# A change to a kernel

A Trainium2 kernel in raw Bass. Each change is traced through the code before it is run; then its result is given, and at the end why.

## The inputs

From the reference program:

~~~python
D_MODEL = 1024
BATCH = 1
SEQ = 512
DEPTH = 1
CONV_WIDTH = 512
CONV_KERNEL = 31
N_HEADS = 8
QK_NOPE_DIM = 64
QK_ROPE_DIM = 32
V_HEAD_DIM = 64
Q_LORA_RANK = 384
KV_LORA_RANK = 256
ROPE_THETA = 10000.0
Q_BLOCK = 128
QK_HEAD_DIM = QK_NOPE_DIM + QK_ROPE_DIM
MLA_WIDTH = N_HEADS * V_HEAD_DIM
D_FF = 2816
FFN_KERNEL = 3
N_BRANCHES = 2
NORM_EPS = 1e-6
IN_SPLITS = (2 * CONV_WIDTH, Q_LORA_RANK, KV_LORA_RANK, QK_ROPE_DIM, N_BRANCHES * D_MODEL)
D_IN = 2 * CONV_WIDTH + Q_LORA_RANK + KV_LORA_RANK + QK_ROPE_DIM + N_BRANCHES * D_MODEL
ATT_HEADS = 8
ATT_HEAD_DIM = 128
KV_LATENT = 256
IDX_HEADS = 8
IDX_DIM = 64
TOPK_MAX = 256
ATT_SCALE = ATT_HEAD_DIM ** -0.5
INDEX_SCALE = (IDX_HEADS ** -0.5) * (IDX_DIM ** -0.5)
DN_HEADS = 8
DN_DK = 128
DN_DV = 128
CONV_WIDTH_2 = 4
CHUNK = 64
N_GROUPS = 4
EXPERTS_PER_GROUP = 8
N_EXPERTS = N_GROUPS * EXPERTS_PER_GROUP
EXPERT_TOPK = 2
EXPERT_FF = 512
MOE_BLOCK = 128
LN_EPS = 1e-5
RMS_EPS = 1e-6
N_IN = sum(COL_SIZES)
def setup_inputs(seed=0):
    out = dict(first_inputs(seed))
    for name, value in second_inputs(seed + 1).items():
        if name != "x":
            out[name + "_2"] = value
    return out
def setup_inputs(seed=0):
    import zlib
    import numpy as np
    out = dict(_drawn_inputs(seed))
    spreads = {}
    factors = {'norm1_g': 4.662,
     'conv_dw_b': 3.056,
     'conv_ln_g': 4.217,
     'conv_ln_b': 4.872,
     'b_conv_out': 3.364,
     'q_norm_g': 8.0,
     'kv_norm_g': 8.0,
     'norm2_g': 3.224,
     'ffn_dw_b': 3.06,
     'b_ada_2': 3.941,
     'kv_norm_g_2': 8.0,
     'dn_norm_g_2': 26.552}
    for name, (base, spread) in spreads.items():
        noise = np.random.default_rng([zlib.crc32(name.encode()), seed]).standard_normal(out[name].shape)
        drawn = base * np.exp(spread * noise) if base else spread * noise
        out[name] = jnp.asarray(drawn.astype(out[name].dtype))
    for name, factor in factors.items():
        out[name] = (out[name] * factor).astype(out[name].dtype)
    return out
~~~

## The kernel

This version passes the check below. Parts that the changes do not touch are left out, as marked.

~~~python
from contextlib import ExitStack
import numpy as np
import concourse.bass as bass
from concourse import mybir
ACT = mybir.ActivationFunctionType
ALU = mybir.AluOpType
AX = mybir.AxisListType
F32 = mybir.dt.float32
I32 = mybir.dt.int32
U32 = mybir.dt.uint32
P = 128
S = 512
TT = S // P
D = 1024
DT = D // P
CW, CK = 512, 31
CT = CW // P
HPAD = CK // 2
H1, NOPE, ROPE, VD = 8, 64, 32, 64
QR, KVR = 384, 256
# ... lines 21 to 25 left out
EPS = 1e-6
# ... lines 27 to 32 left out
        self.emptied = {}
# ... lines 34 to 37 left out
        at = len(self.blocks)
# ... lines 39 to 43 left out
    def job(self, name, i, engine, blocks=None, shared=None):
        n = len(self.jobs)
        self.jobs.append((name, i, engine))
        self.number[name, i] = n
        self.count[engine] += 1
        self.emptied[name, i] = (engine, self.count[engine])
        if blocks is not None:
            at, many = self.weights(blocks), len(blocks)
        elif shared is not None:
            at, many = shared
        else:
            return
        self.first[name, i] = at
        for c in range(at // CHUNK, (at + many - 1) // CHUNK + 1):
            self.last_user[c] = n
def column_blocks(weight, rows, cols):
    return [(weight, k, cols) for k in range(rows // P)]
def span(a, n=P):
    return ("cols", a, n)
# ... lines 63 to 69 left out
def plan_first(p):
    kr = 2 * CW + QR + KVR
    g0 = kr + ROPE
    p.job("ss1", 0, "act")
    for t in range(CT):
        p.job("cgate", t, "act", column_blocks("w_in", D, span(CW + t * P)))
        p.job("cval", t, "dve", column_blocks("w_in", D, span(t * P)))
    for t in range(QR // P):
# ... lines 78 to 85 stand in the diff
        p.job("uq", h, "dve", column_blocks("w_uq", QR, ("rope", base, base + NOPE)))
    for i in range(H1 // 2):
# ... lines 88 to 98 left out
        if i >= 2:
            p.job("pv", i - 2, "dve")
# ... lines 101 to 111 stand in the diff
    p.job("ss2", 0, "act")
    for t in range(FT):
# ... lines 114 to 118 left out
def block_array(inputs, block):
# ... lines 120 to 122 left out
    name, k, cols = block
# ... lines 124 to 142 left out
        for j, at in enumerate((C_WI, C_A, C_B)):
# ... lines 144 to 154 left out
    for i, (w, tiles) in enumerate(((both[:, :D // 2], 4), (both[:, D // 2:], 4), (inputs["w_down_2"][0], 4))):
# ... lines 156 to 166 left out
VECS = {}
def vec_layout():
    at = 0
# ... lines 170 to 175 left out
        VECS[name] = (at, n)
# ... lines 177 to 181 left out
    def put(name, a):
        at, n = VECS[name]
        out[:, at:at + n] = a
# ... lines 185 to 204 left out
class Core:
    def __init__(self, nc, ctx, plan, args):
# ... lines 207 to 209 left out
        self.ps = ctx.enter_context(nc.psum_tensor("banks", [P, BANKS, 512], F32))
        self.ring = self.sb("ring", [P, RING, CHUNK * P])
# ... lines 212 to 218 stand in the diff
        self.route_w = self.sb("route_weights", [P, DT, NG + NE])
        self.route = self.view(RT_, ROUTE)
        rows = nc.dram_tensor("expert_rows", [NB * SLOTS, D], F32, kind="Internal").ap()
# ... lines 222 to 226 left out
    def sb(self, name, shape, dt=F32):
        return self.ctx.enter_context(self.nc.sbuf_tensor(name, shape, dt))
    def sem(self, name):
        if name not in self.sems:
            self.sems[name] = self.ctx.enter_context(self.nc.semaphore(name))
        return self.sems[name]
    def vec(self, name, i=0):
        at = VECS[name][0] + i
        return self.vecs[:, at:at + 1]
    def view(self, at, *shape):
        n = int(np.prod(shape))
        assert at + n <= ARENA, (at, n)
        v = self.arena[:, at:at + n]
        if len(shape) == 2:
            return v.rearrange("p (a b) -> p a b", a=shape[0])
        if len(shape) == 3:
            return v.rearrange("p (a b c) -> p a b c", a=shape[0], b=shape[1])
        return v
    def bank(self, name, i):
        return self.ps[:, self.plan.number[name, i] % BANKS, :]
    def reused(self, name, i):
        return self.plan.number[name, i] >= BANKS
    def bank_free(self, name, i):
        return self.put_away(*self.plan.jobs[self.plan.number[name, i] - BANKS][:2])
    def finished(self, name, i):
        return self.sem("job_done"), self.plan.number[name, i] + 1
    def put_away(self, name, i):
        who, value = self.plan.emptied[name, i]
        return self.sem("emptied_" + who), value
# ... lines 256 to 258 left out
    def weight(self, at, n=1):
        o = at % CHUNK * P
        return self.ring[:, at // CHUNK % RING, o:o + n * P]
    def emptied(self, who, name, i):
        self.given[who] += 1
        assert self.plan.emptied[name, i] == (who, self.given[who]), (name, i, who)
        return self.sem("emptied_" + who)
ARENA = 34936 + 64
X_, H_, BIG_ = 0, 4096, 8192
U_ = BIG_ + FT * S
CV_ = U_ + CT * (S + CK - 1)
C_ = CV_ + CT * S
SQ_ = C_ + 3072
RS_ = SQ_ + 4 * S
TAB_ = RS_ + S
TMP_ = TAB_ + S
O_ = TMP_ + 6 * S
SM_ = O_ + 2048
# ... lines 277 to 279 left out
            sp.wait_ge(c.sem("job_done"), c.plan.last_user[n - RING] + 1)
        sp.dma_start(c.ring[:, n % RING, :], c.args["stream"][n]).then_inc(c.sem(f"weights{n % RING}"), 16)
def first_pe(c, pe):
    x, h = c.view(X_, DT, S), c.view(H_, DT, S)
    qn, kvn = c.view(C_, 3, S), c.view(C_ + 3 * S, 2, S)
    qT, kT, v = c.view(BIG_, H1, S), c.view(BIG_ + 4096, H1, S), c.view(BIG_ + 8192, TT, S)
    sq = c.view(SQ_, 4, S)
    prob, probT = c.view(TMP_, 2, S), c.view(TMP_ + 2 * S, 2, TT, P)
    o, oT = c.view(O_, TT, S), c.view(C_, TT, S)
# ... lines 289 to 312 stand in the diff
    for t in range(CT):
        gemm("cgate", t, lambda k: h[:, k, :], DT)
        gemm("cval", t, lambda k: h[:, k, :], DT)
    for t in range(3):
# ... lines 317 to 328 stand in the diff
    for t in range(TT):
        pe.wait_ge(*c.bank_free("v", t))
        bank = c.bank("v", t)
# ... lines 332 to 335 left out
        m.then_inc(c.sem("job_done"), 1)
# ... lines 337 to 347 left out
                .then_inc(c.sem("job_done"), 1)
# ... lines 349 to 354 left out
            m.then_inc(c.sem("job_done"), 1)
# ... lines 356 to 364 left out
            m.then_inc(c.sem("job_done"), 1)
    for t in range(TT):
        pe.wait_ge(*c.bank_free("ot", t))
        bank = c.bank("ot", t)
# ... lines 369 to 371 left out
        m.then_inc(c.sem("job_done"), 1)
    pe.wait_ge(*c.bank_free("cmean", 0))
    bank = c.bank("cmean", 0)
    pe.wait_ge(c.sem("conv"), CT)
# ... lines 376 to 401 stand in the diff
    qT, kT, v = c.view(BIG_, H1, S), c.view(BIG_ + 4096, H1, S), c.view(BIG_ + 8192, TT, S)
    sq, tmp, rstd = c.view(SQ_, 4, S), c.view(TMP_, 6, S), c.view(RS_, S)
    prob, probT = c.view(TMP_, 2, S), c.view(TMP_ + 2 * S, 2, S)
    o, oT, cv = c.view(O_, TT, S), c.view(C_, TT, S), c.view(CV_, CT, S)
# ... lines 406 to 413 stand in the diff
                a.wait_ge(c.sem("squares_used"), used[0])
            a.activation(sq[:, k % 4, :], source(k), ACT.Square).then_inc(c.sem("squares"), 1)
        used[0] += tiles - 1 - max(tiles - 4, 0)
    def root(name, width, out=None):
        a.wait_ge(*c.finished(name, 0))
        bank = c.bank(name, 0)
        a.activation(rstd if out is None else out, bank, ACT.Sqrt, bias=eps, scale=1.0 / width) \
            .then_inc(c.emptied("act", name, 0), 1)
    a.wait_ge(c.sem("vectors"), 16)
    a.wait_ge(c.sem("constants"), 2)
# ... lines 424 to 429 left out
    for t in range(CT):
        a.wait_ge(*c.finished("cgate", t))
        bank = c.bank("cgate", t)
        if t >= 2:
            a.wait_ge(*c.put_away("cval", t - 2))
        a.activation(tmp[:, t % 2, :], bank, ACT.Sigmoid).then_inc(c.emptied("act", "cgate", t), 1)
    for t in range(3):
        a.wait_ge(*c.finished("qc", t))
        bank = c.bank("qc", t)
# ... lines 439 to 453 stand in the diff
        bank = c.bank("uq", i)
        a.activation(qT[0:NOPE, i, :], bank[0:NOPE], ACT.Copy, scale=(NOPE + ROPE) ** -0.5) \
# ... lines 456 to 458 left out
        bank = c.bank("uk", i)
# ... lines 460 to 463 left out
        bank = c.bank("v", t)
# ... lines 465 to 469 left out
    for i in range(n + 1):
        if i < n:
            a.wait_ge(*c.finished("sc", i))
            bank = c.bank("sc", i)
            a.wait_ge(c.sem("nmax"), i + 1)
            if i >= 2:
                a.wait_ge(*c.finished("pt", i - 2))
            a.activation(prob[:, i % 2, :], bank, ACT.Exp, bias=nmax[:, i % 4:i % 4 + 1],
                         accum_out=rsum[:, i % 4:i % 4 + 1]).then_inc(c.emptied("act", "sc", i), 1)
# ... lines 479 to 487 left out
        bank = c.bank("ot", t)
        a.activation(oT[:, :, t * P:(t + 1) * P], bank.rearrange("p (j q) -> p j q", j=TT), ACT.Copy) \
            .then_inc(c.emptied("act", "ot", t), 1)
    a.wait_ge(*c.finished("cmean", 0))
# ... lines 492 to 515 stand in the diff
        for j, name in enumerate(("fg", "fu")):
# ... lines 517 to 521 left out
            w = VECS["ffn_dw_w"][0] + 3 * f
            a.activation(tmp[:, 2 * (t % 2) + j, :], bank, ACT.Identity, bias=c.vec("ffn_dw_b", f),
# ... lines 524 to 530 stand in the diff
    x, h = c.view(X_, DT, S), c.view(H_, DT, S)
    qc, kvc, kr = c.view(C_, 3, S), c.view(C_ + 3 * S, 2, S), c.view(C_ + 5 * S, S)
    qT = c.view(BIG_, H1, S)
    u, cv = c.view(U_, CT, S + CK - 1), c.view(CV_, CT, S)
    tmp, rstd, tab = c.view(TMP_, 6, S), c.view(RS_, S), c.view(TAB_, S)
# ... lines 536 to 538 left out
    nmax, rsum, rinv = c.view(SM_, 4), c.view(SM_ + 4, 4), c.view(SM_ + 8, 4)
    def rows_times_root(out, source, gain, tiles, name, root):
        for k in range(tiles):
            v.scalar_tensor_tensor(out[:, k, :], source[:, k, :], c.vec(gain, k), root, ALU.mult, ALU.mult) \
                .then_inc(c.sem(name), 1)
    v.wait_ge(c.sem("vectors"), 16)
# ... lines 545 to 571 left out
        bank = c.bank("cval", t)
# ... lines 573 to 590 left out
    def rotate(bank, out, scale):
        v.scalar_tensor_tensor(out[64:96], bank[64:96], scale, tab[64:96], ALU.mult, ALU.mult)
        m = v.scalar_tensor_tensor(tmp[64:96, 5, :], bank[96:P], scale, tab[96:P], ALU.mult, ALU.mult)
        return m
# ... lines 595 to 609 stand in the diff
    rows_times_root(kvc, kvc, "kv_norm_g", 2, "kvn", rstd_kv)
    for i in range(H1):
        v.wait_ge(*c.finished("uq", i))
        bank = c.bank("uq", i)
# ... lines 614 to 625 left out
            v.tensor_reduce(nmax[:, i % 4:i % 4 + 1], bank, AX.X, ALU.max, negate=True).then_inc(c.sem("nmax"), 1)
# ... lines 627 to 658 left out
        bank = c.bank("co", t)
# ... lines 660 to 663 left out
        bank = c.bank("mo", t)
# ... lines 665 to 671 left out
        bank = c.bank("wo", t)
# ... lines 673 to 698 left out
    for t in range(DT):
        v.wait_ge(*c.finished("fd", t))
        bank = c.bank("fd", t)
        v.tensor_tensor(x[:, t, :], x[:, t, :], bank, ALU.add).then_inc(c.emptied("dve", "fd", t), 1)
# ... lines 703 to 708 stand in the diff
    g.wait_ge(c.sem("kr_turned"), 1)
# ... lines 710 to 717 left out
DH = 8
# ... lines 719 to 738 left out
def plan_second(p):
# ... lines 740 to 777 left out
    for t in range(TT):
# ... lines 779 to 800 left out
        for b in (2 * t, 2 * t + 1):
# ... lines 802 to 809 stand in the diff
        p.job("gd", t, "act", column_blocks(w, D, span(C_G + D + t * P)))
# ... lines 811 to 825 left out
QI_, KI_, CK_, MADD_ = B0, B0 + 2048, B0 + 2560, B0 + 3584
QA_, KH_, VH_ = B0 + 5632, B0 + 9728, B0 + 13824
Y_, YT_, PB_ = B0 + 17920, B0 + 19968, B0 + 24064
RS2_ = PB_ + 2048
Q_, K_, V_, BA_ = B0, B0 + 4096, B0 + 8192, B0 + 12288
QE_, ST_, MSK_ = BA_ + 8192, BA_ + 9216, BA_ + 10240
LN_ = Q_
# ... lines 833 to 838 stand in the diff
def sums(c, pe, name, tiles, source, counted, squares, used=True):
    pe.wait_ge(*c.bank_free(name[0], name[1]))
    bank = c.bank(name[0], name[1])
    for k in range(tiles):
        squares[0] += 1
        pe.wait_ge(c.sem(counted), squares[0])
        m = pe.matmul(bank, c.ones[:, :], source(k), start=k == 0, stop=k == tiles - 1)
        m.then_inc(c.sem("job_done") if k == tiles - 1 else c.sem("squares2_used"), 1)
def second_pe(c, pe):
    x, h = c.view(X_, DT, S), c.view(H_, DT, S)
    qi, ki, ck = c.view(QI_, 4, S), c.view(KI_, S), c.view(CK_, 2, S)
    qa, kh, vh = c.view(QA_, HA, S), c.view(KH_, HA, S), c.view(VH_, TT, D)
    y, prob, probT = c.view(Y_, 2, D), c.view(PB_, 2, S), c.view(PB_ + 1024, 2, TT, P)
    sq = c.view(Y_, 4, S)
# ... lines 853 to 870 stand in the diff
        pe.wait_ge(*c.bank_free("sm", t))
        bank = c.bank("sm", t)
        pe.wait_ge(*c.landed(c.plan.first["sm", t]))
# ... lines 874 to 876 left out
        m.then_inc(done, 1)
# ... lines 878 to 882 left out
        t, hd = 1 + i // IH, i % IH
        r = 64 * (hd % 2)
        pe.wait_ge(*c.bank_free("is", i))
        bank = c.bank("is", i)
# ... lines 887 to 897 left out
        bank = c.bank("vh", i)
# ... lines 899 to 904 left out
    for i in range(n + 2):
# ... lines 906 to 921 left out
        if i >= 2:
# ... lines 923 to 932 left out
            if hd == HA - 1:
                for f in range(2):
                    pe.wait_ge(*c.bank_free("y2", 2 * t + f))
# ... lines 936 to 940 left out
                    m.then_inc(done, 1)
# ... lines 942 to 948 stand in the diff
    pe.wait_ge(*c.bank_free("G", 0))
    bank = c.bank("G", 0)
# ... lines 951 to 954 left out
    m.then_inc(done, 1)
    q, k_, v_ = c.view(Q_, DH, S), c.view(K_, DH, S), c.view(V_, DH, S)
    st = c.view(ST_, DH, P)
    def arr(b, i):
        return c.view(BA_ + (b % 2) * 4096 + 512 * i, 4, P)
    def heads(b):
        return range(4 * (b % 2), 4 * (b % 2) + 4)
    def each(name, b, f):
        pe.wait_ge(*c.bank_free(name, b))
        bank = c.bank(name, b)
        for j, hd in enumerate(heads(b)):
            m = f(bank[:, j * P:(j + 1) * P], j, hd)
        m.then_inc(done, 1)
    def mm(out, lhsT, rhs, start=True, stop=True):
        return pe.matmul(out, lhsT, rhs, start=start, stop=stop)
    for t in range(TT):
# ... lines 971 to 983 stand in the diff
            each("la", b, lambda o, j, hd: pe.transpose(o, arr(b, 3)[:, j, :], c.ident[:, :]))
# ... lines 985 to 1003 left out
        for b in pair:
            pe.wait_ge(*c.put_away("w", b))
            if t:
                pe.wait_ge(*c.put_away("st", b - 2))
# ... lines 1008 to 1010 left out
        for b in pair:
# ... lines 1012 to 1031 stand in the diff
        gemm("wo2", t, lambda k: mg[:, k, :], DT)
    pe.wait_ge(*c.bank_free("lmean", 0))
    bank = c.bank("lmean", 0)
# ... lines 1035 to 1037 left out
    m.then_inc(done, 1)
# ... lines 1039 to 1043 left out
        bank = c.bank("rt", t)
# ... lines 1045 to 1052 left out
        bank = c.bank("ht", i)
# ... lines 1054 to 1061 left out
        bank = c.bank("rank", t)
# ... lines 1063 to 1067 left out
    bank = c.bank("total", 0)
# ... lines 1069 to 1074 left out
        bank = c.bank("xt", i)
# ... lines 1076 to 1078 left out
def second_act(c, a):
    x, h = c.view(X_, DT, S), c.view(H_, DT, S)
    qi, ki, ck = c.view(QI_, 4, S), c.view(KI_, S), c.view(CK_, 2, S)
    qa, kh, vh = c.view(QA_, HA, S), c.view(KH_, HA, S), c.view(VH_, TT, D)
    y, yT, prob, probT = c.view(Y_, 2, D), c.view(YT_, DT, S), c.view(PB_, 2, S), c.view(PB_ + 1024, 2, S)
    sq, sqb, relu = c.view(Y_, 4, S), c.view(BA_, 4, S), c.view(PB_, 4, S)
    rstd = c.view(RS2_, S)
    sm = c.small
    sem = c.sem
    def put(name, i, out, func=ACT.Copy, cols=512, **kw):
# ... lines 1089 to 1096 stand in the diff
    for t in range(TT):
        a.wait_ge(*c.finished("sm", t))
        bank = c.bank("sm", t)
        a.activation(tokens(sm, WI_S)[:, t, :], bank[:, 0:8], ACT.Copy, scale=INDEX_SCALE)
        a.activation(tokens(sm, ARAW_S)[:, t, :], bank[:, 8:16], ACT.Copy)
        a.activation(tokens(sm, BETA_S)[:, t, :], bank[:, 16:24], ACT.Sigmoid).then_inc(c.emptied("act", "sm", t), 1)
    for t in range(2):
        a.wait_ge(*c.finished("ck", t))
        bank = c.bank("ck", t)
        a.activation(sq[:, t, :], bank, ACT.Square).then_inc(sem("squares2"), 1)
# ... lines 1107 to 1119 left out
    araw, tmp, tmp2 = sm[:, ARAW_S:ARAW_S + 32], sm[:, TMP_S:TMP_S + 32], sm[:, TMP2_S:TMP2_S + 32]
    a.wait_ge(c.sem("a_abs"), 1)
    a.activation(tmp, tmp, ACT.Exp, scale=-1.0)
    a.drain()
    a.activation(tmp, tmp, ACT.Ln, bias=1.0)
# ... lines 1125 to 1146 left out
    qkv = c.view(Q_, 24, S)
    a.wait_ge(*c.put_away("o2", n - 1))
    for t in range(24):
        a.wait_ge(*c.finished("dc", t))
        bank = c.bank("dc", t)
# ... lines 1152 to 1169 stand in the diff
    a.drain()
    a.activation(sm[:, EG_S:EG_S + 32], sm[:, CUM_S:CUM_S + 32], ACT.Exp)
    a.activation(sm[:, EL_S:EL_S + 32], sm[:, LAST_S:LAST_S + 32], ACT.Exp)
    a.wait_ge(c.sem("g_tail"), 1)
    a.activation(sm[:, ET_S:ET_S + 32], sm[:, ET_S:ET_S + 32], ACT.Exp).then_inc(sem("g_exps"), 1)
    def arr(b, i):
        return c.view(BA_ + (b % 2) * 4096 + 512 * i, S)
    q = c.view(Q_, DH, S)
    for t in range(TT):
# ... lines 1179 to 1190 left out
            put("u", b, arr(b, 3))
        for b in pair:
# ... lines 1193 to 1211 stand in the diff
            a.wait_ge(*c.put_away("ba", t - 2))
        put("ga", t, gate[:, t % 2, :], ACT.Sigmoid)
# ... lines 1214 to 1216 left out
    mean, rs, sql = c.view(LN_ + 2048, S), c.view(LN_ + 2560, S), c.view(LN_, 4, S)
# ... lines 1218 to 1222 left out
        a.activation(sql[:, k % 4, :], x[:, k, :], ACT.Square).then_inc(sem("squares2"), 1)
# ... lines 1224 to 1236 left out
def second_dve(c, v):
    x, h = c.view(X_, DT, S), c.view(H_, DT, S)
    ck, madd = c.view(CK_, 2, S), c.view(MADD_, TT, S)
    y, prob = c.view(Y_, 2, D), c.view(PB_, 2, S)
# ... lines 1241 to 1250 stand in the diff
    v.tensor_tensor(araw, araw, sm[:, DTB_S:DTB_S + 32], ALU.add)
# ... lines 1252 to 1254 left out
    v.tensor_tensor(tmp, tmp, araw, ALU.max).then_inc(sem("a_abs"), 1)
# ... lines 1256 to 1265 left out
        t, hd = 1 + i // IH, i % IH
# ... lines 1267 to 1302 left out
    for i in range(n + 2):
# ... lines 1304 to 1315 left out
        if i >= 2:
# ... lines 1317 to 1325 left out
                v.wait_ge(*c.put_away("y2", 2 * (t - 2) + 1))
# ... lines 1327 to 1341 stand in the diff
        v.wait_ge(c.sem("last_tap"), t + 1)
        w = VECS["conv_w_2"][0] + 4 * t
        for s in (1, 2, 3):
            m = v.scalar_tensor_tensor(qkv[:, t, s:S], bank[:, 0:S - s], c.vecs[:, w + 3 - s:w + 4 - s],
                                       qkv[:, t, s:S], ALU.mult, ALU.add)
# ... lines 1347 to 1359 stand in the diff
    def per_head(table, t, b):
        g0 = 4 * (b % 2)
        return tokens(sm, table)[:, t, g0:g0 + 4].unsqueeze(2).to_broadcast([P, 4, P])
    def wide(bank):
        return bank.rearrange("p (j q) -> p j q", j=4)
    q = c.view(Q_, DH, S)
    st = c.view(ST_, DH, P)
# ... lines 1367 to 1371 left out
    for t in range(TT):
        pair = (2 * t, 2 * t + 1)
        for b in pair:
            g0 = 4 * (b % 2)
            if t:
                v.wait_ge(*c.finished("st", b - 2))
            v.wait_ge(*c.finished("kt", b))
            bank = c.bank("kt", b)
            v.tensor_tensor(arr(b, 0), wide(bank), per_head(KB_S, t, b), ALU.mult)
# ... lines 1381 to 1387 stand in the diff
            v.drain()
            v.tensor_scalar(arr(b, 5), arr(b, 7), 0.0, None, ALU.max)
            v.drain()
            v.tensor_scalar(arr(b, 7), arr(b, 7), 0.0, None, ALU.min).then_inc(sem("decays"), 1)
            v.wait_ge(c.sem("decay_masked"), 2 * b + 1)
# ... lines 1393 to 1400 stand in the diff
            v.tensor_tensor(arr(b, 3), arr(b, 3), c.ident[:, :].unsqueeze(1).to_broadcast([P, 4, P]), ALU.add) \
# ... lines 1402 to 1405 left out
            v.tensor_tensor(arr(b, 4), wide(bank), arr(b, 7), ALU.mult).then_inc(c.emptied("dve", "qk", b), 1)
            v.wait_ge(*c.put_away("gb", b))
            qs = q[:, g0:g0 + 4, t * P:(t + 1) * P]
# ... lines 1409 to 1432 left out
        for b in pair:
            v.wait_ge(*c.finished("st", b))
            bank = c.bank("st", b)
            g0 = 4 * (b % 2)
            for j in range(4):
                el = tokens(sm, EL_S)[:, t, g0 + j:g0 + j + 1]
                m = v.scalar_tensor_tensor(st[:, g0 + j, :], st[:, g0 + j, :], el, bank[:, j * P:(j + 1) * P],
# ... lines 1440 to 1454 stand in the diff
        v.wait_ge(*c.finished("ba", t))
        bank = c.bank("ba", t)
# ... lines 1457 to 1459 left out
        bank = c.bank("bd", t)
# ... lines 1461 to 1467 left out
        bank = c.bank("wo2", t)
        v.scalar_tensor_tensor(x[:, t, :], bank, c.mod[:, 16 + t:17 + t], x[:, t, :], ALU.mult, ALU.add) \
            .then_inc(c.emptied("dve", "wo2", t), 1)
    mean, rs = c.view(LN_ + 2048, S), c.view(LN_ + 2560, S)
# ... lines 1472 to 1483 left out
    for k in range(DT):
        v.tensor_scalar(h[:, k, :], x[:, k, :], c.mod[:, 32 + k:33 + k], c.mod[:, 24 + k:25 + k], ALU.mult, ALU.add) \
# ... lines 1486 to 1491 stand in the diff
    for t in range(1, TT):
# ... lines 1493 to 1538 left out
def modulation(c, v):
# ... lines 1540 to 1542 left out
    for i in range(MOD_TILES):
        v.wait_ge(c.sem(f"ada{i % 4}"), 16 * (i // 4 + 1))
        v.tensor_tensor_reduce(out=product, in0=bufs[:, i % 4, :], in1=row, scale=1.0, scalar=0.0,
                               op0=ALU.mult, op1=ALU.add, accum_out=c.mod[:, i:i + 1]).then_inc(c.sem("ada_used"), 1)
        v.drain()
        yield
    v.wait_ge(c.sem("vectors"), 16)
    at, n = VECS["b_ada_2"]
    v.tensor_tensor(c.mod[:, :], c.mod[:, :], c.vecs[:, at:at + n], ALU.add)
    v.drain()
# ... lines 1553 to 1559 stand in the diff
    a.activation(row, row, ACT.Silu).then_inc(c.sem("condition"), 1)
# ... lines 1561 to 1667 left out
        bank = c.bank("xt", i)
# ... lines 1669 to 1746 left out
def experts_sp(c, sp):
    chunks = len(c.plan.blocks) // CHUNK
    def load(n, part):
        sp.dma_start(expert_place(c, n, part), c.args["experts"][n, part]).then_inc(c.sem(f"expert{part}_{n % 3}"), 16)
    def rows(n):
# ... lines 1752 to 1758 stand in the diff
    sp.wait_ge(*c.put_away("bd", DT - 1))
    load(1, 2)
    sp.wait_ge(*c.finished("ba", DT - 1))
    load(2, 0)
    for i in range(1, RING):
        sp.wait_ge(c.sem("job_done"), c.plan.last_user[chunks - 4 + i] + 1)
# ... lines 1765 to 1924 left out
        a.activation(z, z, ACT.Identity, bias=fin[:, t:t + 1]).then_inc(c.sem("last_centred"), 1)
# ... lines 1926 to 1957 left out
        v.tensor_tensor(z, z, lnb, ALU.add).then_inc(c.sem("finished"), 1)
# ... lines 1959 to 1970 left out
    for at, name in ((LNG_, "ln_g_row"), (LNB_, "ln_b_row")):
        sp.dma_start(c.view(at, D), c.args[name].to_broadcast([P, D])).then_inc(c.sem("norm_rows"), 16)
    for t in range(TT):
        sp.wait_ge(c.sem("finished"), t + 1)
# ... lines 1975 to 1979 left out
    g.memset(c.ones[:, :], 1.0).then_inc(c.sem("constants"), 1)
    g.drain()
    g.affine_select(out=c.ident[:, :], in_=c.ones[:, :], compare_op=ALU.is_equal, fill=0.0, base=0,
                    pattern=[[-1, P]], channel_multiplier=1).then_inc(c.sem("constants"), 1)
# ... lines 1984 to 2022 left out
            sp.dma_start(c.vecs[:, :], args["vecs"]).then_inc(c.sem("vectors"), 16)
# ... lines 2024 to 2061 left out
~~~

## The check

Each version is built for the chip and then run in the instruction-level simulator with its race detector on. The run must end, and the outputs must be finite and agree with the reference within bounds. A version can fail by a data race, a semaphore race, a deadlock, NaN or inf, wrong values, a read of memory that it has not written, or a refusal by the build. The simulator fills memory that was never written with NaN and refuses most reads of bytes that still belong to an earlier tile.

## Change 1, to the kernel above

~~~diff
--- before.py
+++ after.py
@@ -78,8 +78,8 @@
         p.job("qc", t, "act", column_blocks("w_in", D, span(2 * CW + t * P)))
     for t in range(KVR // P):
         p.job("kvc", t, "act", column_blocks("w_in", D, span(2 * CW + QR + t * P)))
+    p.job("ssq", 0, "act")
     p.job("kr", 0, "dve", column_blocks("w_in", D, ("rope", None, kr)))
-    p.job("ssq", 0, "act")
     p.job("sskv", 0, "act")
     for h in range(H1):
         base = h * (NOPE + ROPE)
@@ -101,11 +101,12 @@
     for t in range(TT):
         p.job("ot", t, "act")
     p.job("cmean", 0, "act")
-    p.job("cvar", 0, "act")
     for t in range(DT):
         p.job("g1", t, "act", column_blocks("w_in", D, span(g0 + t * P)))
+        if t == 0:
+            p.job("cvar", 0, "act")
+        p.job("g2", t, "act", column_blocks("w_in", D, span(g0 + D + t * P)))
         p.job("co", t, "dve", column_blocks("w_conv_out", CW, span(t * P)))
-        p.job("g2", t, "act", column_blocks("w_in", D, span(g0 + D + t * P)))
         p.job("mo", t, "dve", column_blocks("w_mla_out", H1 * VD, span(t * P)))
     for t in range(DT):
         p.job("wo", t, "dve", column_blocks("w_out", D, span(t * P)))
@@ -212,7 +213,7 @@
         self.ident = self.sb("ident", [P, P])
         self.ones = self.sb("ones", [P, P])
         self.vecs = self.sb("vecs", [P, NVEC])
-        self.cons = self.sb("cons", [P, 4])
+        self.cons = self.sb("cons", [P, 4 + DT])
         self.arena = self.sb("arena", [P, ARENA])
         self.small = self.sb("small", [P, SMALL])
         self.mod = self.sb("modulation", [P, MOD_TILES])
@@ -289,24 +290,27 @@
     cv, mg, act = c.view(CV_, CT, S), c.view(BIG_, DT, S), c.view(BIG_, FT, S)
     sq_used = c.sem("squares_used")
     squares = [0, 0]
-    def gemm(name, i, rhs, tiles):
+    def gemm(name, i, rhs, tiles, ready=None):
         if c.reused(name, i):
             pe.wait_ge(*c.bank_free(name, i))
         bank, at = c.bank(name, i), c.plan.first[name, i]
         for k in range(tiles):
             if k == 0 or (at + k) % CHUNK == 0:
                 pe.wait_ge(*c.landed(at + k))
+            if ready:
+                pe.wait_ge(c.sem(ready), k + 1)
             m = pe.matmul(bank, c.weight(at + k), rhs(k), start=k == 0, stop=k == tiles - 1)
         m.then_inc(c.sem("job_done"), 1)
-    def column_sums(name, tiles, counted="squares"):
-        if c.reused(name, 0):
+    def column_sum(name, k, tiles):
+        if k == 0 and c.reused(name, 0):
             pe.wait_ge(*c.bank_free(name, 0))
-        bank = c.bank(name, 0)
+        squares[0] += 1
+        pe.wait_ge(c.sem("squares"), squares[0])
+        m = pe.matmul(c.bank(name, 0), c.ones[:, :], sq[:, k % 4, :], start=k == 0, stop=k == tiles - 1)
+        m.then_inc(c.sem("job_done") if k == tiles - 1 else sq_used, 1)
+    def column_sums(name, tiles):
         for k in range(tiles):
-            squares[0] += 1
-            pe.wait_ge(c.sem(counted), squares[0])
-            m = pe.matmul(bank, c.ones[:, :], sq[:, k % 4, :], start=k == 0, stop=k == tiles - 1)
-            m.then_inc(c.sem("job_done") if k == tiles - 1 else sq_used, 1)
+            column_sum(name, k, tiles)
     pe.wait_ge(c.sem("constants"), 2)
     column_sums("ss1", DT)
     pe.wait_ge(c.sem("h1"), DT)
@@ -317,12 +321,11 @@
         gemm("qc", t, lambda k: h[:, k, :], DT)
     for t in range(2):
         gemm("kvc", t, lambda k: h[:, k, :], DT)
+    column_sums("ssq", 3)
     gemm("kr", 0, lambda k: h[:, k, :], DT)
-    column_sums("ssq", 3)
     column_sums("sskv", 2)
-    pe.wait_ge(c.sem("qn"), 3)
     for i in range(H1):
-        gemm("uq", i, lambda k: qn[:, k, :], 3)
+        gemm("uq", i, lambda k: qn[:, k, :], 3, ready=None if i else "qn")
     pe.wait_ge(c.sem("kvn"), 2)
     for i in range(H1 // 2):
         gemm("uk", i, lambda k: kvn[:, k, :], 2)
@@ -376,26 +379,31 @@
     for k in range(CT):
         m = pe.matmul(bank, c.ones[:, :], cv[:, k, :], start=k == 0, stop=k == CT - 1)
     m.then_inc(c.sem("job_done"), 1)
-    column_sums("cvar", CT)
     for t in range(DT):
         gemm("g1", t, lambda k: h[:, k, :], DT)
-        pe.wait_ge(c.sem("cn"), CT)
-        gemm("co", t, lambda k: cv[:, k, :], CT)
+        if t == 0:
+            column_sums("cvar", CT)
         gemm("g2", t, lambda k: h[:, k, :], DT)
+        gemm("co", t, lambda k: cv[:, k, :], CT, ready=None if t else "cn")
         pe.wait_ge(*c.put_away("ot", TT - 1))
         gemm("mo", t, lambda k: oT[:, k, :], TT)
     pe.wait_ge(*c.put_away("mo", DT - 1))
     for t in range(DT):
         gemm("wo", t, lambda k: mg[:, k, :], DT)
-    column_sums("ss2", DT)
-    pe.wait_ge(c.sem("h2"), DT)
+        if t >= 2:
+            column_sum("ss2", t - 2, DT)
+    for k in (DT - 2, DT - 1):
+        column_sum("ss2", k, DT)
     for t in range(FT):
-        gemm("fg", t, lambda k: h[:, k, :], DT)
+        gemm("fg", t, lambda k: h[:, k, :], DT, ready=None if t else "h2")
         gemm("fu", t, lambda k: h[:, k, :], DT)
     pe.wait_ge(c.sem("act"), FT)
     for t in range(DT):
         gemm("fd", t, lambda k: act[:, k, :], FT)
-    column_sums("ssf", DT)
+        if t >= 2:
+            column_sum("ssf", t - 2, DT)
+    for k in (DT - 2, DT - 1):
+        column_sum("ssf", k, DT)
 def first_act(c, a):
     x, h = c.view(X_, DT, S), c.view(H_, DT, S)
     qc, kvc, kr = c.view(C_, 3, S), c.view(C_ + 3 * S, 2, S), c.view(C_ + 5 * S, S)
@@ -406,8 +414,10 @@
     nmax, rsum = c.view(SM_, 4), c.view(SM_ + 4, 4)
     eps = c.cons[:, 0:1]
     used = [0]
-    def squares(source, tiles, before=lambda k: None):
+    def squares(source, tiles, before=lambda k: None, tables=False):
         for k in range(tiles):
+            if tables and k == tiles - 1:
+                a.activation(nmax[:, 3:4], eps, ACT.Sqrt)
             before(k)
             if k >= 4:
                 used[0] += 1
@@ -439,15 +449,16 @@
         a.activation(sq[:, t, :], bank, ACT.Square).then_inc(c.sem("squares"), 1)
         a.activation(qc[:, t, :], bank, ACT.Copy).then_inc(c.emptied("act", "qc", t), 1)
     used[0] += 2
-    a.wait_ge(*c.finished("ssq", 0))
+    a.wait_ge(c.sem("h1"), DT)
     for t in range(2):
         a.wait_ge(*c.finished("kvc", t))
         bank = c.bank("kvc", t)
-        a.activation(sq[:, t, :], bank, ACT.Square).then_inc(c.sem("squares"), 1)
         a.activation(kvc[:, t, :], bank, ACT.Copy).then_inc(c.emptied("act", "kvc", t), 1)
+    root("ssq", QR)
+    a.drain()
+    for t in range(2):
+        a.activation(sq[:, t, :], kvc[:, t, :], ACT.Square).then_inc(c.sem("squares"), 1)
     used[0] += 1
-    a.wait_ge(c.sem("h1"), DT)
-    root("ssq", QR)
     root("sskv", KVR, c.view(TMP_ + 2 * S, S))
     for i in range(H1):
         a.wait_ge(*c.finished("uq", i))
@@ -492,24 +503,28 @@
     bank = c.bank("cmean", 0)
     a.activation(tmp[:, 4, :], bank, ACT.Copy, scale=1.0 / CW).then_inc(c.emptied("act", "cmean", 0), 1)
     squares(lambda k: cv[:, k, :], CT, lambda k: a.wait_ge(c.sem("centred"), k + 1))
+    a.wait_ge(*c.finished("g1", 0))
+    bank = c.bank("g1", 0)
+    a.activation(tmp[:, 0, :], bank, ACT.Sigmoid).then_inc(c.emptied("act", "g1", 0), 1)
     root("cvar", CW)
     for k in range(CT):
         a.wait_ge(c.sem("scaled"), k + 1)
         a.activation(cv[:, k, :], cv[:, k, :], ACT.Silu, bias=c.vec("conv_ln_b", k), scale=c.vec("conv_ln_g", k)) \
             .then_inc(c.sem("cn"), 1)
     for t in range(DT):
-        a.wait_ge(*c.finished("g1", t))
-        bank = c.bank("g1", t)
-        if t >= 2:
-            a.wait_ge(*c.put_away("co", t - 2))
-        a.activation(tmp[:, t % 2, :], bank, ACT.Sigmoid).then_inc(c.emptied("act", "g1", t), 1)
+        if t:
+            a.wait_ge(*c.finished("g1", t))
+            bank = c.bank("g1", t)
+            if t >= 2:
+                a.wait_ge(*c.put_away("co", t - 2))
+            a.activation(tmp[:, t % 2, :], bank, ACT.Sigmoid).then_inc(c.emptied("act", "g1", t), 1)
         a.wait_ge(*c.finished("g2", t))
         bank = c.bank("g2", t)
         if t >= 2:
             a.wait_ge(*c.put_away("mo", t - 2))
         a.activation(tmp[:, 2 + t % 2, :], bank, ACT.Sigmoid).then_inc(c.emptied("act", "g2", t), 1)
     modulation_act(c, a)
-    squares(lambda k: x[:, k, :], DT, lambda k: a.wait_ge(*c.put_away("wo", k)))
+    squares(lambda k: x[:, k, :], DT, lambda k: a.wait_ge(*c.put_away("wo", k)), True)
     a.wait_ge(c.sem("scaled"), CT)
     root("ss2", D)
     for t in range(FT):
@@ -524,7 +539,7 @@
                          scale=c.vecs[:, w + 1:w + 2]).then_inc(c.sem("middle_tap"), 1)
         a.wait_ge(*c.put_away("fg", t))
         a.activation(tmp[:, 2 * (t % 2), :], tmp[:, 2 * (t % 2), :], ACT.Silu).then_inc(c.sem("gate_silu"), 1)
-    squares(lambda k: x[:, k, :], DT, lambda k: a.wait_ge(*c.put_away("fd", k)))
+    squares(lambda k: x[:, k, :], DT, lambda k: a.wait_ge(*c.put_away("fd", k)), True)
     a.wait_ge(c.sem("h2"), DT)
     root("ssf", D)
 def first_dve(c, v):
@@ -595,15 +610,15 @@
     for _ in range(12):
         next(taps)
     v.wait_ge(c.sem("table"), 1)
+    v.wait_ge(*c.put_away("ssq", 0))
+    v.reciprocal(rstd, rstd)
+    v.drain()
+    rows_times_root(qc, qc, "q_norm_g", 3, "qn", rstd)
     v.wait_ge(*c.finished("kr", 0))
     bank = c.bank("kr", 0)
     rotate(bank, kr, 1.0).then_inc(c.emptied("dve", "kr", 0), 1)
     v.drain()
     v.tensor_tensor(kr[64:96], kr[64:96], tmp[64:96, 5, :], ALU.add).then_inc(c.sem("kr_turned"), 1)
-    v.wait_ge(*c.put_away("ssq", 0))
-    v.reciprocal(rstd, rstd)
-    v.drain()
-    rows_times_root(qc, qc, "q_norm_g", 3, "qn", rstd)
     v.wait_ge(*c.put_away("sskv", 0))
     v.reciprocal(rstd_kv, rstd_kv)
     v.drain()
@@ -703,6 +718,9 @@
     v.wait_ge(*c.put_away("ssf", 0))
     v.reciprocal(rstd, rstd)
     v.drain()
+    for k in range(DT):
+        v.scalar_tensor_tensor(h[:, k, :], x[:, k, :], c.cons[:, 4 + k:5 + k], rstd, ALU.mult, ALU.mult) \
+            .then_inc(c.sem("final_scaled"), 1)
     rows_times_root(x, x, "norm_f_g", DT, "block1", rstd)
 def first_pool(c, g):
     kT, kr = c.view(BIG_ + 4096, H1, S), c.view(C_ + 5 * S, S)
@@ -802,8 +820,9 @@
             p.job("o", b, "act")
             p.job("st", b, "dve")
     for h in range(DH):
-        p.job("sso", h, "act")
         p.job("z", h, "act", column_blocks(w, D, span(C_Z + h * P)))
+    for b in range(2 * TT):
+        p.job("oT", b, "dve")
     for t in range(DT):
         p.job("ga", t, "act", column_blocks(w, D, span(C_G + t * P)))
         p.job("ba", t, "dve", column_blocks("w_br_att_2", D, span(t * P)))
@@ -833,6 +852,7 @@
 (WI_S, ARAW_S, G_S, BETA_S, CUM_S, LAST_S, EG_S, ET_S, EL_S, KB_S, NALOG_S, DTB_S, TMP_S, TMP2_S) = \
     (32 * i for i in range(14))
 M8_S, NM_S, RSUM_S, RINV_S = 448, 472, 476, 480
+SQ_S, SK_S, RK_S, BK_S, BV_S, SO_S = WI_S, ARAW_S, TMP_S, TMP2_S, NALOG_S, DTB_S
 SMALL = 576
 def tokens(small, at):
     return small[:, at:at + 32].rearrange("p (t h) -> p t h", t=TT)
@@ -853,18 +873,19 @@
     sqb = c.view(BA_, 4, S)
     done = c.sem("job_done")
     squares = [0]
-    def gemm(name, i, rhs, tiles):
+    def gemm(name, i, rhs, tiles, ready=None):
         if c.reused(name, i):
             pe.wait_ge(*c.bank_free(name, i))
         bank, at = c.bank(name, i), c.plan.first[name, i]
         for k in range(tiles):
             if k == 0 or (at + k) % CHUNK == 0:
                 pe.wait_ge(*c.landed(at + k))
+            if ready:
+                pe.wait_ge(c.sem(ready), k + 1)
             m = pe.matmul(bank, c.weight(at + k), rhs(k), start=k == 0, stop=k == tiles - 1)
         m.then_inc(c.sem("job_done"), 1)
     pe.wait_ge(c.sem("constants"), 2)
-    pe.wait_ge(c.sem("h"), DT)
-    gemm("ki", 0, lambda k: h[:, k, :], DT)
+    gemm("ki", 0, lambda k: h[:, k, :], DT, ready="h")
     for t in range(4):
         gemm("qi", t, lambda k: h[:, k, :], DT)
     for t in range(TT):
@@ -942,7 +963,14 @@
     for t in range(24):
         gemm("dc", t, lambda k: h[:, k, :], DT)
         if 2 <= t < 18:
-            sums(c, pe, ("l2", t - 2), 1, lambda k: sqb[:, (t - 2) % 4, :], "squares2", squares)
+            pe.wait_ge(*c.bank_free("l2", t - 2))
+            bank = c.bank("l2", t - 2)
+            squares[0] += 1
+            pe.wait_ge(c.sem("squares2"), squares[0])
+            for k in range(TT):
+                m = pe.matmul(bank[:, k:k + 1], sqb[:, (t - 2) % 4, k * P:(k + 1) * P], c.ones[:, 0:1],
+                              start=True, stop=True)
+            m.then_inc(done, 1)
     pe.wait_ge(c.sem("masks"), 1)
     tri = c.view(MSK_, 9, P)[:, 7, :]
     g = tokens(c.small, G_S)
@@ -971,13 +999,12 @@
         ts = slice(t * P, (t + 1) * P)
         pair = (2 * t, 2 * t + 1)
         for b in pair:
-            pe.wait_ge(c.sem("k_norm"), 4 * (b % 2) + 4)
+            pe.wait_ge(c.sem("qkv_silu"), 8 + 4 * (b % 2) + 4)
             each("kt", b, lambda o, j, hd: pe.transpose(o, k_[:, hd, ts], c.ident[:, :]))
-            pe.wait_ge(c.sem("v_silu"), 4 * (b % 2) + 4)
+            pe.wait_ge(c.sem("qkv_silu"), 16 + 4 * (b % 2) + 4)
             each("vt", b, lambda o, j, hd: pe.transpose(o, v_[:, hd, ts], c.ident[:, :]))
             each("gb", b, lambda o, j, hd: mm(o, g[:, t, hd:hd + 1].to_broadcast([P, P]), tri))
             each("kk", b, lambda o, j, hd: mm(o, k_[:, hd, ts], k_[:, hd, ts]))
-            pe.wait_ge(c.sem("q_norm"), 4 * (b % 2) + 4)
             each("qk", b, lambda o, j, hd: mm(o, k_[:, hd, ts], q[:, hd, ts]))
         for b in pair:
             pe.wait_ge(c.sem("unit"), b + 1)
@@ -1012,20 +1039,23 @@
             pe.wait_ge(*c.put_away("ws", b))
             pe.wait_ge(c.sem("q_decayed"), b + 1)
             def out(o, j, hd):
-                mm(o, st[:, hd, :], q[:, hd, ts], stop=False)
-                return mm(o, arr(b, 5)[:, j, :], arr(b, 4)[:, j, :], start=False)
+                mm(o, q[:, hd, ts], st[:, hd, :], stop=False)
+                return mm(o, arr(b, 4)[:, j, :], arr(b, 5)[:, j, :], start=False)
             each("o", b, out)
             each("st", b, lambda o, j, hd: mm(o, arr(b, 1)[:, j, :], arr(b, 5)[:, j, :]))
     for hd in range(DH):
-        sums(c, pe, ("sso", hd), 1, lambda k: sqb[:, hd % 4, :], "squares2", squares)
         gemm("z", hd, lambda k: h[:, k, :], DT)
+    for b in range(2 * TT):
+        ts = slice(b // 2 * P, b // 2 * P + P)
+        pe.wait_ge(c.sem("o_scaled"), b + 1)
+        each("oT", b, lambda o, j, hd: pe.transpose(o, q[:, hd, ts], c.ident[:, :]))
     yT, mg = c.view(K_, DT, S), c.view(V_, DT, S)
     pe.wait_ge(c.sem("y_back"), 16)
     for t in range(DT):
         gemm("ga", t, lambda k: h[:, k, :], DT)
         gemm("ba", t, lambda k: yT[:, k, :], DT)
         gemm("gd", t, lambda k: h[:, k, :], DT)
-        pe.wait_ge(c.sem("y_dn"), DT)
+        pe.wait_ge(*c.put_away("oT", 2 * TT - 1))
         gemm("bd", t, lambda k: q[:, k, :], DT)
     pe.wait_ge(*c.put_away("bd", DT - 1))
     for t in range(DT):
@@ -1089,8 +1119,10 @@
         a.wait_ge(*c.finished(name, i))
         bank = c.bank(name, i)
         a.activation(out, bank[:, 0:cols], func, **kw).then_inc(c.emptied("act", name, i), 1)
-    a.wait_ge(c.sem("vectors"), 16)
-    a.wait_ge(c.sem("constants"), 2)
+    a.wait_ge(c.sem("mod"), 1)
+    for k in range(DT):
+        a.wait_ge(c.sem("final_scaled"), k + 1)
+        a.activation(h[:, k, :], h[:, k, :], ACT.Identity, bias=c.mod[:, k:k + 1]).then_inc(sem("h"), 1)
     put("ki", 0, ki)
     for t in range(4):
         put("qi", t, qi[:, t, :])
@@ -1152,18 +1184,17 @@
         w = VECS["conv_w_2"][0] + 4 * t
         a.activation(qkv[:, t, :], bank, ACT.Copy, scale=c.vecs[:, w + 3:w + 4]).then_inc(sem("last_tap"), 1)
         a.wait_ge(*c.put_away("dc", t))
-        m = a.activation(qkv[:, t, :], qkv[:, t, :], ACT.Silu)
+        a.activation(qkv[:, t, :], qkv[:, t, :], ACT.Silu).then_inc(sem("qkv_silu"), 1)
         if t < 16:
             a.drain()
             if t >= 4:
                 a.wait_ge(*c.finished("l2", t - 4))
             a.activation(sqb[:, t % 4, :], qkv[:, t, :], ACT.Square).then_inc(sem("squares2"), 1)
-        else:
-            m.then_inc(sem("v_silu"), 1)
         if 2 <= t < 18:
-            if t >= 3:
-                a.wait_ge(c.sem("l2_used"), t - 2)
-            put("l2", t - 2, rstd, ACT.Sqrt, bias=c.cons[:, 0:1])
+            put("l2", t - 2, tokens(sm, SQ_S if t < 10 else SK_S)[:, :, (t - 2) % 8], cols=TT)
+        if t == 20:
+            a.wait_ge(c.sem("k_root"), 1)
+            a.activation(sm[:, BV_S:BV_S + 32], sm[:, RK_S:RK_S + 32], ACT.Sqrt).then_inc(sem("k_rooted"), 1)
     a.wait_ge(*c.finished("G", 0))
     bank = c.bank("G", 0)
     a.activation(sm[:, CUM_S:CUM_S + 64], bank[:, 0:64], ACT.Copy).then_inc(c.emptied("act", "G", 0), 1)
@@ -1193,19 +1224,19 @@
             a.wait_ge(*c.finished("o", b))
             bank = c.bank("o", b)
             g0 = 4 * (b % 2)
+            for j in range(4):
+                at = SO_S + 8 * t + g0 + j
+                a.activation(c.view(QE_ + 512 * (b % 2) + j * P, P), bank[:, j * P:(j + 1) * P], ACT.Square,
+                             accum_out=sm[:, at:at + 1])
             a.activation(q[:, g0:g0 + 4, t * P:(t + 1) * P], bank.rearrange("p (j q) -> p j q", j=4), ACT.Copy) \
                 .then_inc(c.emptied("act", "o", b), 1)
-    rs, zt = c.view(BA_ + 2048, 2, S), c.view(BA_ + 3072, 2, S)
+        a.drain()
+    zt = c.view(BA_, DH, S)
     a.wait_ge(*c.put_away("st", 7))
-    a.wait_ge(*c.put_away("o", 7))
+    a.wait_ge(c.sem("o_power"), 1)
+    a.activation(sm[:, SO_S:SO_S + 32], sm[:, SO_S:SO_S + 32], ACT.Sqrt).then_inc(sem("o_root"), 1)
     for hd in range(DH):
-        if hd >= 4:
-            a.wait_ge(*c.finished("sso", hd - 4))
-        a.activation(sqb[:, hd % 4, :], q[:, hd, :], ACT.Square).then_inc(sem("squares2"), 1)
-        if hd >= 2:
-            a.wait_ge(c.sem("y_dn"), hd - 1)
-        put("sso", hd, rs[:, hd % 2, :], ACT.Sqrt, bias=c.cons[:, 0:1], scale=1.0 / P)
-        put("z", hd, zt[:, hd % 2, :], ACT.Silu)
+        put("z", hd, zt[:, hd, :], ACT.Silu)
     gate = c.view(BA_ + 4096, 4, S)
     for t in range(DT):
         if t >= 2:
@@ -1241,10 +1272,6 @@
     relu, score, work = c.view(PB_, 4, S), c.view(YT_, 3, S), c.view(YT_ + 1536, 3, S)
     rstd = c.view(RS2_, S)
     sm, sem = c.small, c.sem
-    v.wait_ge(c.sem("mod"), 1)
-    for k in range(DT):
-        v.tensor_scalar(h[:, k, :], x[:, k, :], c.mod[:, 8 + k:9 + k], c.mod[:, k:k + 1], ALU.mult, ALU.add) \
-            .then_inc(sem("h"), 1)
     v.wait_ge(*c.put_away("sm", TT - 1))
     v.wait_ge(c.sem("decay_params"), 32)
     araw, tmp, tmp2 = sm[:, ARAW_S:ARAW_S + 32], sm[:, TMP_S:TMP_S + 32], sm[:, TMP2_S:TMP2_S + 32]
@@ -1327,15 +1354,6 @@
             v.tensor_scalar(y[:, t % 2, hd * P:(hd + 1) * P], bank[:, 0:AD], rinv, None, ALU.mult) \
                 .then_inc(c.emptied("dve", "o2", j), 1)
     qkv = c.view(Q_, 24, S)
-    def norm(t):
-        v.wait_ge(*c.put_away("l2", t))
-        v.reciprocal(rstd, rstd)
-        v.drain()
-        scale = P ** -0.5 if t < 8 else 1.0
-        v.scalar_tensor_tensor(qkv[:, t, :], qkv[:, t, :], scale, rstd, ALU.mult, ALU.mult) \
-            .then_inc(sem("q_norm" if t < 8 else "k_norm"), 1)
-        v.drain()
-        v.memset(sm[:, TMP2_S:TMP2_S + 1], 0.0).then_inc(sem("l2_used"), 1)
     for t in range(24):
         v.wait_ge(*c.finished("dc", t))
         bank = c.bank("dc", t)
@@ -1347,13 +1365,23 @@
             if s < 3:
                 v.drain()
         m.then_inc(c.emptied("dve", "dc", t), 1)
-        if 2 <= t < 18:
-            norm(t - 2)
+        if t == 19:
+            rk, bk, bv = sm[:, RK_S:RK_S + 32], sm[:, BK_S:BK_S + 32], sm[:, BV_S:BV_S + 32]
+            beta = sm[:, BETA_S:BETA_S + 32]
+            v.wait_ge(*c.put_away("l2", 15))
+            v.tensor_scalar(rk, sm[:, SK_S:SK_S + 32], EPS, None, ALU.add)
+            v.drain()
+            v.reciprocal(rk, rk).then_inc(sem("k_root"), 1)
+            v.drain()
+            v.tensor_tensor(bk, rk, beta, ALU.mult)
+            v.tensor_scalar(sm[:, SQ_S:SQ_S + 32], sm[:, SQ_S:SQ_S + 32], P * EPS, P * EPS * EPS, ALU.mult, ALU.add)
+    v.wait_ge(c.sem("k_rooted"), 1)
+    v.tensor_tensor(bv, bv, beta, ALU.mult)
     v.wait_ge(*c.put_away("G", 0))
     cum, last = sm[:, CUM_S:CUM_S + 32], sm[:, LAST_S:LAST_S + 32]
     v.tensor_tensor(sm[:, ET_S:ET_S + 32], last, cum, ALU.subtract).then_inc(sem("g_tail"), 1)
     v.wait_ge(c.sem("g_exps"), 1)
-    v.tensor_tensor(sm[:, KB_S:KB_S + 32], sm[:, BETA_S:BETA_S + 32], sm[:, EG_S:EG_S + 32], ALU.mult)
+    v.tensor_tensor(sm[:, KB_S:KB_S + 32], bk, sm[:, EG_S:EG_S + 32], ALU.mult)
     v.drain()
     def arr(b, i):
         return c.view(BA_ + (b % 2) * 4096 + 512 * i, 4, P)
@@ -1381,7 +1409,7 @@
             v.tensor_tensor(arr(b, 1), wide(bank), per_head(ET_S, t, b), ALU.mult).then_inc(c.emptied("dve", "kt", b), 1)
             v.wait_ge(*c.finished("vt", b))
             bank = c.bank("vt", b)
-            v.tensor_tensor(arr(b, 2), wide(bank), per_head(BETA_S, t, b), ALU.mult).then_inc(c.emptied("dve", "vt", b), 1)
+            v.tensor_tensor(arr(b, 2), wide(bank), per_head(BV_S, t, b), ALU.mult).then_inc(c.emptied("dve", "vt", b), 1)
             v.wait_ge(*c.finished("gb", b))
             bank = c.bank("gb", b)
             v.tensor_tensor(arr(b, 7), wide(bank), per_head(CUM_S, t, b), ALU.subtract)
@@ -1393,8 +1421,8 @@
             v.wait_ge(*c.finished("kk", b))
             bank = c.bank("kk", b)
             for j in range(4):
-                beta = tokens(sm, BETA_S)[:, t, g0 + j:g0 + j + 1]
-                m = v.scalar_tensor_tensor(arr(b, 3)[:, j, :], bank[:, j * P:(j + 1) * P], beta, arr(b, 5)[:, j, :],
+                beta_k = tokens(sm, BK_S)[:, t, g0 + j:g0 + j + 1]
+                m = v.scalar_tensor_tensor(arr(b, 3)[:, j, :], bank[:, j * P:(j + 1) * P], beta_k, arr(b, 5)[:, j, :],
                                            ALU.mult, ALU.mult)
             m.then_inc(c.emptied("dve", "kk", b), 1)
             v.drain()
@@ -1440,15 +1468,25 @@
                                            ALU.mult, ALU.add)
             m.then_inc(c.emptied("dve", "st", b), 1)
         v.drain()
-    rs, zt = c.view(BA_ + 2048, 2, S), c.view(BA_ + 3072, 2, S)
-    for hd in range(DH):
-        v.wait_ge(*c.put_away("sso", hd))
-        v.reciprocal(rs[:, hd % 2, :], rs[:, hd % 2, :])
-        v.drain()
-        v.scalar_tensor_tensor(q[:, hd, :], q[:, hd, :], c.vec("dn_norm_g_2"), rs[:, hd % 2, :], ALU.mult, ALU.mult)
-        v.drain()
-        v.wait_ge(*c.put_away("z", hd))
-        v.tensor_tensor(q[:, hd, :], q[:, hd, :], zt[:, hd % 2, :], ALU.mult).then_inc(sem("y_dn"), 1)
+    zt = c.view(BA_, DH, S)
+    power = sm[:, SO_S:SO_S + 32]
+    v.wait_ge(*c.put_away("o", 2 * TT - 1))
+    v.scalar_tensor_tensor(power, power, 1.0 / P, sm[:, SQ_S:SQ_S + 32], ALU.mult, ALU.add).then_inc(sem("o_power"), 1)
+    v.wait_ge(c.sem("o_root"), 1)
+    v.reciprocal(power, power)
+    v.drain()
+    for b in range(2 * TT):
+        t, g0 = b // 2, 4 * (b % 2)
+        qs = q[:, g0:g0 + 4, t * P:(t + 1) * P]
+        v.tensor_tensor(qs, qs, per_head(SO_S, t, b), ALU.mult).then_inc(sem("o_scaled"), 1)
+    v.wait_ge(*c.put_away("z", DH - 1))
+    for b in range(2 * TT):
+        t, g0 = b // 2, 4 * (b % 2)
+        v.wait_ge(*c.finished("oT", b))
+        bank = c.bank("oT", b)
+        v.scalar_tensor_tensor(q[:, g0:g0 + 4, t * P:(t + 1) * P], wide(bank), c.vec("dn_norm_g_2"),
+                               zt[:, g0:g0 + 4, t * P:(t + 1) * P], ALU.mult, ALU.mult) \
+            .then_inc(c.emptied("dve", "oT", b), 1)
     gate, mg, tmp = c.view(BA_ + 4096, 4, S), c.view(V_, DT, S), c.view(BA_ + 6144, S)
     for t in range(DT):
         v.wait_ge(*c.put_away("ga", t))
@@ -1486,6 +1524,7 @@
             .then_inc(sem("h3"), 1)
 def second_pool(c, g):
     g.wait_ge(c.sem("h"), DT)
+    g.wait_ge(c.sem("block1"), DT)
     score, madd = c.view(YT_, 3, S), c.view(MADD_, TT, S)
     g.memset(madd[:, 0, 0:P], 0.0)
     g.memset(c.cons[:, 1:2], LN_EPS)
@@ -1553,7 +1592,9 @@
     v.tensor_scalar(c.mod[:, 8:24], c.mod[:, 8:24], 1.0, None, ALU.add)
     v.tensor_scalar(c.mod[:, 32:48], c.mod[:, 32:48], 1.0, None, ALU.add)
     v.drain()
-    v.memset(c.cons[:, 3:4], 0.0).then_inc(c.sem("mod"), 1)
+    at, n = VECS["norm_f_g"]
+    v.tensor_tensor(c.cons[:, 4:4 + DT], c.mod[:, 8:16], c.vecs[:, at:at + n], ALU.mult).then_inc(c.sem("mod"), 1)
+    v.drain()
 def modulation_act(c, a):
     row = c.view(ADA_, D)
     a.wait_ge(c.sem("condition_in"), 16)
@@ -1752,7 +1793,7 @@
         for side in range(2):
             sp.dma_start(rows_view(c, n)[side * SLOTS:(side + 1) * SLOTS], slot_rows(c.xs_blocks, n)[side]) \
                 .then_inc(c.sem(f"rows{n % 3}"), 16)
-    sp.wait_ge(c.sem("y_dn"), DT)
+    sp.wait_ge(*c.put_away("oT", 2 * TT - 1))
     load(1, 1)
     sp.wait_ge(c.sem("job_done"), c.plan.last_user[chunks - 4] + 1)
     load(0, 0)
~~~

### Trace

1. The hunks in order.
 - Plan, first block: "ssq" goes before "kr"; "cvar" goes between g1 0 and g2 0; g2 goes before co.
 - `cons` grows from 4 to 4 + DT columns.
 - `first_pe`: per-tile waits (`ready`), ss2 and ssf summed between the wo and fd products.
 - `first_act`: a Sqrt into `nmax[:, 3:4]`, kvc squares taken later, g1 0 taken early.
 - `first_dve`: q norm ahead of kr; h written with `final_scaled`.
 - Plan, second block: sso goes, "oT" comes.
 - Six aliases in `small`; l2 becomes token columns; q/k norms are folded into BK, BV and SQ.
 - o is transposed to [token, dv]; output norm, z and oT rewritten.
 - `h` is now incremented by ACT; the pool also waits for `block1`; `modulation` writes `cons[:, 4:12]`; SP waits on oT.

2. Job order, first block. The numbers run ss1 0, cgate/cval 1 to 8, qc 9 to 11, kvc 12 and 13, ssq 14, kr 15, sskv 16, uq from 17. PE issues kvc, `column_sums("ssq", 3)`, kr, sskv, which is the same order. ACT empties kvc 0, kvc 1, ssq, sskv, as the plan counts them. Slots `sq[:, 0]` and `sq[:, 1]` are rewritten only after `root("ssq", QR)`, which waits for ssq to finish. `a.drain()` stands between the kvc copies and their squares. Old readers of `rstd` are covered, because `a.wait_ge(c.sem("h1"), DT)` still precedes the root.

3. Is qc complete before DVE scales it? DVE waits `put_away("ssq", 0)`, an ACT increment later than the qc copies on a strict FIFO engine. uq 0 waits qn ≥ 1, 2, 3 at k = 0, 1, 2. Later uq products follow on PE. kvc is rewritten only after sskv is put away. This closes.

4. cvar: PE runs g1 0, cvar, g2 0, co 0, mo 0. ACT runs cmean, the squares, g1 0, the cvar root, the four Silu, g2 0. Could PE and ACT wait on each other? cvar needs four squares, which ACT issues before it waits for g1 0, and g1 0 precedes cvar on PE. co 0 waits cn 1 to 4, which need only cvar. No cycle. `tmp[:, 0]` formerly held prob; ACT has already emptied every ot, which follows the last transposes of prob.

5. ss2: at t = 2 the sum k = 0 waits squares for tile 0, which needs wo 0 put away. At t = 7 it takes k = 5; then k = 6 and 7 follow. Only k = 7 increments `job_done`, after wo 7, as the numbering requires. Does its bank collide? With eight banks ss2 uses wo 0's bank, and `bank_free` waits for wo 0; wo 2 to 7 lie in other banks. ACT at k = 4 needs one `squares_used`, given at t = 2. The used count is 4 + 3 = 7 = DT - 1, matching PE. ssf runs alike over fd.

6. The Sqrt into `nmax[:, 3:4]`: its earlier readers are ACT's own Exp instructions and its DVE writers were ordered by `nmax`. No later read of it in this block is printed.

7. Final scaling. `h = x * cons * rstd` overwrites h after ssf is put away, so every PE read of h has ended. cons 4 to 11 come from `modulation` on DVE, with a drain after. Has that generator ended by then? The driving lines are left out; `second_dve` formerly waited for `mod` as its first act on the same queue, so the generator must end before it. The printed tail of `first_dve` holds no driver, which points to an earlier place. ACT waits `mod` and `final_scaled` k + 1, adds `c.mod[:, k]`, and increments `h`. This gives x·rstd·gain·(1+scale)+shift. x is rewritten only afterwards by DVE in order.

8. Aliases in `small`. WI_S is overwritten by ACT only after `put_away("o2", n - 1)`, which follows the DVE index work. ARAW, TMP, TMP2, NALOG and DTB served the decay parameters, finished earlier. Sizes are 32 columns each, as [4, 8].

9. l2: for t = 2, four matmuls with `sqb[:, 0, k*P:(k+1)*P]` as stationary and one column of ones give [token, 1] in columns 0 to 3. Each has start and stop. Does a later start erase column 0? The Trainium skill's PSUM page says the first matmul's flag clears written bits, not data, so single-matmul groups survive. ACT copies to `tokens(...)[:, :, 0]`; t = 9 goes to index 7 of SQ, t = 10 to index 0 of SK, t = 17 to index 7. sqb reuse waits for l2 t - 4.

10. DVE at t = 19 waits `put_away("l2", 15)`, made by ACT at t = 17. It gives `k_root`; ACT waits at t = 20, after its own `last_tap` increment of 21 and after dc 20 is emptied, which DVE does after its t = 19 block. No cycle. `k_rooted` then guards BV. BV is drained by the drain after KB, and `bk`, which KB itself reads, by the drains between the taps of dc 20 to 23.

11. Algebra: with n the key norm and w = u/n, w_i = (beta/n)v_i - (beta/n²)Sᵀk_i. BV = beta/n and BK = beta/n², and KB uses bk. The state sum k·w uses raw k. For q the omitted factor enters the norm: eps·P·(sq+eps) = P·EPS·sq + P·EPS², exactly the tensor_scalar on SQ. The values agree apart from rounding.

12. PE waits `qkv_silu` 12 or 16 for keys and 20 or 24 for values; q tiles are 1 to 8, covered. The removed `q_norm` wait is subsumed.

13. o: q[dk, token] as stationary with st[dk, dv] gives [token, dv]; arr 4 [key, token] with arr 5 [key, dv] agrees. ACT's Square dump goes to QE_ + 512·(b%2), within the 1024 columns up to ST_. Who else reads QE_? The lines that use it are left out; the o product already waits `q_decayed` b + 1, and a drain ends each t. SO index 8t + g0 + j matches SQ's layout.

14. oT: DVE waits o 7, then `o_power`, ACT's root, reciprocal, eight in-place scalings. PE transposes b after `o_scaled` b + 1, following all z. DVE writes q slice b only after `finished("oT", b)`, with z 7 put away. One input is PSUM, zt is SBUF, and the gain is per dv partition, which the transposed layout needs. zt occupies BA_ to BA_+4096, free after st 7 is emptied; gate starts at BA_+4096. Banks: oT b follows z b by eight jobs, emptied by ACT without waiting for oT. bd and SP wait for oT 7, the last DVE access that `y_dn` marked.

15. `squares2` loses eight increments on ACT and eight counts on PE, so the later sums still match. The pool's new `block1` wait is reached because DVE finishes it unconditionally.

16. No fault follows from the printed lines. The riskiest new access is the read of `cons[:, 4 + k]` at the end of `first_dve`, closed by the drain at the end of `modulation` if it ends there, as step 7 argues. Next is the QE_ dump, closed by `q_decayed`. The forecast is a pass.

Verdict before the run: it passes the check (chance of passing: 77 in 100).

### Result

The version passed the check. It also gave the right result on a Trainium2 chip.

## Why change 1 passed

A near version deadlocked:

~~~text
DeadlockException: Deadlock detected!
simulate(): machine quiescent with 23 timeline(s) still parked — deadlock:
  core 0 I-10869: parked on SemWait { wait: SyncWait { sync_type: semaphore, id: 197, ant_name: Some("silu"), wait_mode: sem_ge_imm, wait_value: Some(1), wait_reg: None }, receive_overhead_ns: 7 }
  core 0 I-11513: parked on SemWait { wait: SyncWait { sync_type: semaphore, id: 153, ant_name: Some("output_read"), wait_mode: sem_ge_imm, wait_value: Some(1), wait_reg: None }, receive_overhead_ns: 8 }
[cut]
~~~

From that version to this one:

~~~diff
--- before.py
+++ after.py
@@ -1794,5 +1794,5 @@
             sp.dma_start(rows_view(c, n)[side * SLOTS:(side + 1) * SLOTS], slot_rows(c.xs_blocks, n)[side]) \
                 .then_inc(c.sem(f"rows{n % 3}"), 16)
-    sp.wait_ge(c.sem("y_dn"), DT)
+    sp.wait_ge(*c.put_away("oT", 2 * TT - 1))
     load(1, 1)
     sp.wait_ge(c.sem("job_done"), c.plan.last_user[chunks - 4] + 1)
~~~

The easiest place to break was a wait in another function on a semaphore whose increments this change removes. The old output-norm loop ended in `.then_inc(sem("y_dn"), 1)`, eight times. The new DVE code marks its last write of each q slice with `.then_inc(c.emptied("dve", "oT", b), 1)`, so no printed line raises `y_dn` any more. Three printed waits named it: `a.wait_ge(c.sem("y_dn"), hd - 1)` in ACT's old output-norm loop, which the change deletes, the one before `bd` on PE, and the one at the head of `experts_sp`. The last two became `put_away("oT", 2 * TT - 1)`, the eighth and last `oT` job.

The near version differs only in the SP line: it kept `sp.wait_ge(c.sem("y_dn"), DT)`. `sem` creates a semaphore for any name asked for, so the build raises no objection, and the value stays 0 against a threshold of 8. SP stops before `load(1, 1)` and every expert load behind it. The message shows `silu` at threshold 1 and `output_read` at threshold 1 parked; likely both follow from the loads in `experts_sp` that SP never issues. The parked `y_dn` wait itself is not in the printed part of the message; it follows from the code.

The rule comes from the code: a `wait_ge` passes only if enough increments exist. In the passing version the `oT` increments depend on PE transposes, `o_scaled` and `z`, none of which waits for the expert loads in the printed lines.

The trace in hindsight. The forecast was right. Step 14 decided it: "bd and SP wait for oT 7" closes the line on which the near version differs, though it is argued as ordering; that `y_dn` has no increment left is not said.

Step 4 is false in "cn 1 to 4, which need only cvar": each Silu also waits for `scaled`, and in ACT's queue stands behind `finished("g1", 0)`. The conclusion stands, since PE issues g1 0 before cvar.

Step 7 guessed where the `modulation` driver runs; step 13 left the readers of QE_ open; step 5 took eight banks, whose constant is left out. The pass settles these doubts for the simulator, and the correct chip result agrees. Step 16 ranked the cons read and the QE_ dump riskiest, not the SP wait.

To carry over. When a rewrite removes the instructions that increment a named semaphore, look for every wait on that name in all engine functions, including DMA queues for a later phase, and check that each that is still needed has moved to an increment that still exists and marks the last access that it guards.
